# A change to a kernel

A Trainium2 kernel in raw Bass. Each change is traced through the code before it is run; then its result is given, and at the end why.

## The inputs

From the reference program:

~~~python
D_MODEL = 2048
BATCH = 1
SEQ = 256
DEPTH = 1
CHUNK = 64
D_MIX = D_MODEL
D_A = D_MIX // 2
D_B = D_MIX - D_A
GROUP_DIM = 64
N_GROUPS_A = D_A // GROUP_DIM
N_GROUPS_B = D_B // GROUP_DIM
CONV_A_WIDTH = 3
CONV_B_WIDTH = 31
D_IN = 3 * D_A + 2 * D_B
D_FF = 4 * D_MODEL
EPS = 1e-6
HEAD_DIM = 128
H_A = 4
H_B = 6
H_C = 6
N_HEADS = H_A + H_B + H_C
H_SOFT = H_B + H_C
MIX_WIDTH = N_HEADS * HEAD_DIM
N_BRANCH = 3
D_FF_2 = -(-(8 * D_MODEL) // (3 * 256)) * 256
Q_BLOCK = 128
MOBA_BLOCK = 256
MOBA_TOPK = 3
MOBA_Q_CHUNK = 32
DILATIONS = ((128, 1), (512, 4), (2048, 16))
BAND_BLOCK = 128
N_BUCKETS = 32
MAX_DISTANCE = 2048
RMS_EPS = 1e-6
NEG_INF = -1e30
_drawn_inputs = setup_inputs
def setup_inputs(seed=0):
    out = dict(first_inputs(seed))
    for name, value in second_inputs(seed + 1).items():
        if name != "x":
            out[name + "_2"] = value
    return out
def setup_inputs(seed=0):
    import zlib
    import numpy as np
    out = dict(_drawn_inputs(seed))
    spreads = {}
    factors = {'ln_b_gain': 5.358,
     'ln_b_bias': 6.458,
     'mix_post_gain': 3.519,
     'mlp_pre_gain': 4.043,
     'mlp_post_gain': 4.452,
     'g_mix_2': 8.0,
     'q_gain_2': 8.0,
     'k_gain_2': 8.0,
     'g_ffn_2': 6.31}
    for name, (base, spread) in spreads.items():
        noise = np.random.default_rng([zlib.crc32(name.encode()), seed]).standard_normal(out[name].shape)
        drawn = base * np.exp(spread * noise) if base else spread * noise
        out[name] = __import__('jax').numpy.asarray(drawn.astype(out[name].dtype))
    for name, factor in factors.items():
        out[name] = (out[name] * factor).astype(out[name].dtype)
    return out
~~~

## The kernel

This version passes the check below. Parts that the changes do not touch are left out, as marked.

~~~python
from contextlib import ExitStack
import concourse.bass as bass
import numpy as np
from concourse import mybir
F32 = mybir.dt.float32
F32R = mybir.dt.float32r
U16 = mybir.dt.uint16
ACT = mybir.ActivationFunctionType
ALU = mybir.AluOpType
AX = mybir.AxisListType
P = 128
D = 2048
S = 256
TT = S // P
W = 512
NCH = D // W
RING = 4
KS = 2
KT = D // P
SPU = KT // KS
EPS = 1e-6
D_A = D // 2
K_A, K_B = 3, 31
# ... lines 24 to 40 left out
U_IN, U_OUT, U_MLP, U_QK, U_V, U_G0, U_B0, U_J, U_OUT2, U_FF = 0, 10, 14, 18, 26, 30, 33, 36, 54, 58
MLP_BLOCKS = FF1 // D
FF_PAIRS, FF_SLOTS = (4, 4, 3), (SPU, SPU, 6)
FORM_TILE = {"B11": 0, "T2": 0, "T3": 1, "B21": 2, "B22": 3, "T1": 4, "T4": 4}
SUMS = ("T1", "T2", "T3", "T4")
UP = ("B11", (0, 2), "T2", (0, 3), "T3", (0, 4), "T1", (0, 5), "B21", (0, 6), "T4", (0, 7), "B22",
      (1, 2), (1, 3), (1, 4), (1, 5), (1, 6), (1, 7))
DOWN = ("B11", (0, 2), "T2", (0, 3), "T3", (1, 2), "T1", (1, 3), "B21", (0, 4), "T4", (0, 5), "B22",
        (1, 4), (1, 5), (0, 6), (0, 7), (1, 6), (1, 7))
QUAD = len(UP)
class Schedule:
    def __init__(self):
        self.kind, self.loads, self.pair, self.quads, self.stage = [], 0, {}, [], {}
    def plain(self, n):
        for _ in range(n):
            self.kind.append((None, self.loads, None))
            self.loads += 1
    def begin(self, name):
        self.stage[name] = len(self.kind)
    def pair_of_units(self, name, order):
        self.pair[name] = len(self.kind)
        if order is None:
            self.plain(2 * SPU)
            return
        for step in order:
            if isinstance(step, str):
                self.kind.append((step, None, len(self.quads)))
            else:
                self.plain(1)
        self.quads.append(name)
def schedule():
    plan = Schedule()
# ... lines 73 to 76 left out
    for b in range(MLP_BLOCKS):
        for i in range(2):
            plan.pair_of_units(("up", b, i), None if (b, i) == (0, 0) else UP)
        for i in range(2):
            plan.pair_of_units(("down", b, i), None if (b, i) == (MLP_BLOCKS - 1, 1) else DOWN)
    for name, n in (("qk", 64), ("v", 32), ("g0", 24), ("b0", 8), ("j", 96), ("out2", 32)):
        plan.begin(name)
        plan.plain(n)
    plan.begin("ff")
# ... lines 86 to 93 stand in the diff
USE = {r: g for g, (form, r, _) in enumerate(KIND) if form is None}
# ... lines 95 to 100 stand in the diff
S_X, S_YA, S_YB, S_N1, S_MLP, S_N2, S_O, S_M, S_N3, S_FF = 0, 8, 12, 16, 24, 56, 64, 80, 88, 96
K_QK, K_ATT = 8, 24
X_MLP, X_QK, X_M, X_N3, X_FF = 0, 16, 24, 28, 32
IN_COLS = [3 * D_A, 4 * D_A, 3 * D_A + W, 4 * D_A + W, D_A, 2 * D_A, D_A + W, 2 * D_A + W, 0, W]
SSUM = (0, 2, 5, 7, 10, 12, 14)
ATT_SLOTS = (7, 11, 15, 18, 22, 25, 27, 30, 32, 35, 37, 39, 42, 44, 47, 49, 52, 54)
BR_SLOTS = (H_STICK // KS, H_BLOCK // KS, H_DIL // KS)
def build_program(nc, t):
    ctx = ExitStack()
    with ctx:
# ... lines 111 to 121 left out
        a_hi = at("a_hi", 48, [P, KT, S], F32R)
        a_lo = at("a_lo", 64, [P, KT, S], F32R)
        b_hi = at("b_hi", 80, [P, KT, S], F32R)
        b_lo = at("b_lo", 96, [P, KT, S], F32R)
# ... lines 126 to 132 left out
        wide = at("wide", 112, [P, TT, NCH, W])
# ... lines 134 to 146 left out
        planes, planesT, joined = {}, {}, {}
        for stage, kb in (("ff", 144), ("qk", 176), ("mix", 112)):
# ... lines 149 to 152 left out
        x_hi = at("x_hi", 176, [P, 4, KS, P], F32R)
        x_lo = at("x_lo", 180, [P, 4, KS, P], F32R)
        x_val = at("x_val", 176, [P, 2 * KS, S])
        x_sum = at("x_sum", 180, [P, 4, KS, P])
        xd_hi = at("xd_hi", 184, [P, 4, KS, P], F32R)
        xd_lo = at("xd_lo", 207, [P, 4, KS, P], F32R)
        xd_sum = at("xd_sum", 207, [P, 4, KS, P])
        parts = at("parts", 211, [P, 4, W])
# ... lines 161 to 165 left out
        ev = at("ev", 188, [P, 2, TT, W])
        zz = at("zz", 196, [P, TT, W])
# ... lines 168 to 197 left out
        acc = ps("acc", [P, 2, TT, W])
# ... lines 199 to 206 left out
        slot_used = sem("slot_used")
        evacuated = sem("evacuated")
# ... lines 209 to 212 left out
        z_ready = sem("z_ready")
        planes_ready = sem("planes_ready")
        planes_turned = sem("planes_turned")
        join_done = sem("join_done")
        ev_read = sem("ev_read")
# ... lines 218 to 241 left out
        h_ready = sem("h_ready")
# ... lines 243 to 256 left out
        folded = sem("folded")
# ... lines 258 to 269 left out
        x_step = sem("x_step")
        x_hi_ok = sem("x_hi_ok")
        x_ok = sem("x_ok")
        e1_out = sem("e1_out")
        u2_made = sem("u2_made")
        u3_made = sem("u3_made")
        mixed = sem("mixed")
        unit0_out = sem("unit0_out")
        unit1_out = sem("unit1_out")
        parts_added = sem("parts_added")
        rectified = sem("rectified")
        silu_done = sem("silu_done")
# ... lines 282 to 290 left out
        w_dn2 = t["w_down_2"][0].rearrange("(k p) n -> p k n", p=P)
# ... lines 292 to 327 left out
        def _(sp):
            loads = [0]
            def load(src):
                r = loads[0]
                if r >= RING:
                    sp.wait_ge(lo_ready, USE[r - RING] + 1)
                sp.dma_start(raw[:, r % RING, 0:src.shape[1]], src).then_inc(landed[r % RING], 16)
                loads[0] += 1
            def ks(s):
                return slice(KS * s, KS * s + KS)
            def turn_planes(n, stage):
                if stage == "ff" and n:
                    sp.wait_ge(join_done, 2 * n)
                for tk in range(TT):
                    sp.wait_ge(planes_ready, 2 * n + tk + 1)
                    sp.dma_start(
                        planesT[stage].rearrange("p t k s -> p (t k) s")[:, :, tk * P:(tk + 1) * P],
                        planes[stage][:, tk].rearrange("p t c -> p (t c)"), transpose=True
                    ).then_inc(planes_turned, 16)
# ... lines 347 to 359 left out
            for u in range(10):
# ... lines 361 to 369 left out
                if u == 1:
# ... lines 371 to 373 left out
                    sp.dma_start(cols[:, KT:3 * P], t["cols"][:, KT:3 * P]).then_inc(cols_in, 16)
                    sp.dma_start(ident[:, :], t["ident"]).then_inc(ident_in, 16)
            for j in range(NCH // 2):
                for i in range(2 * SPU):
                    part, unit, s = i // SPU, i // RING % 2, i % RING
                    c0 = (2 * j + unit) * W
                    load(w_out[:, ks(part * RING + s), c0:c0 + W])
            def load_block(q, tile, src):
                if q == 0:
                    sp.wait_ge(slot_used, G_MLP)
                    sp.wait_ge(h_ready, NCH)
# ... lines 385 to 391 stand in the diff
                sp.dma_start(quad_raw[:, tile], src).then_inc(quad_in[tile], 16)
            def pair_src(name, unit, s):
                stage, b, i = name
                if stage == "up":
                    c0 = b * D + (2 * i + unit) * W
                    return w_up[:, ks(s), c0:c0 + W]
# ... lines 398 to 409 stand in the diff
                    blocks = {k + 3: tile for k, tile in blocks.items()}
                for k, (unit, s) in enumerate(steps):
                    for stage, n in turns.get(k, ()):
                        turn_planes(n, stage)
                    load(pair_src(name, unit, s))
                    if following in QUADS and k in blocks:
                        tile = blocks[k]
                        load_block(QUADS.index(following), tile, pair_src(following, tile % 2, tile // 2))
            mlp_pairs = [(stage, b, i) for b in range(MLP_BLOCKS) for stage in ("up", "down")
                         for i in range(2)]
            for name, following in zip(mlp_pairs, mlp_pairs[1:] + [None]):
                stage, b, i = name
                x, turns = X_MLP + b * NCH, {}
                if (stage, i) == ("up", 1):
                    turns = {0: [("ff", x)], 6: [("ff", x + 1)]} if b == 0 else {
                        3: [("ff", x)], 9: [("ff", x + 1)]}
                if (stage, i) == ("down", 0):
                    turns = {3: [("ff", x + 2)], 9: [("ff", x + 3)]}
# ... lines 428 to 442 left out
            for j in range(1, NCH):
                for b in range(3):
                    for s in range(SPU):
                        if (b, s) == (1, 1):
                            turn_planes(X_M + j - 1, "mix")
                        c0 = (3 + b) * D + j * W
                        load(w_in2[:, ks(s), c0:c0 + W])
                for s in range(SPU):
                    load(w_br[:, ks(s), j * W:(j + 1) * W])
            for j in range(NCH):
                for s in range(SPU):
                    if (j, s) == (1, 1):
                        turn_planes(X_M + 3, "mix")
# ... lines 456 to 477 stand in the diff
            for tk in range(TT):
                sp.wait_ge(h_ready, 4 * NCH + tk)
                sp.dma_start(out_v[:, tk, NCH - 1], h[:, tk, NCH - 1]).then_inc(out_stored, 16)
            sp.wait_ge(out_stored, 16 * (NCH + 1))
        @block.tensor
        def _(pe):
            def slots(g0, u, s_from, s_to, hi, lo, split0=None, n=SPU, k0=0, pair=0, row=None):
                if s_from == 0 and not (isinstance(u, int) and u < 2):
                    pe.wait_ge(evacuated, u - 1)
                for s in range(s_from, s_to):
                    if row is not None:
                        pe.wait_ge(row_lo, row)
                    elif split0 is not None:
                        pe.wait_ge(split_lo, split0 + s + 1)
                    pe.wait_ge(lo_ready, g0 + (s + 1))
                    ring = (g0 + s) % RING
                    for k in range(KS):
                        if row is not None and k:
                            pe.wait_ge(split_lo, split0 + 1)
# ... lines 497 to 505 left out
                    mm.then_inc(slot_used, 1)
            def by_tile(g0, s_from, n, pair):
                for tk in range(TT):
                    for s in range(s_from, n):
                        pe.wait_ge(lo_ready, g0 + (s + 1))
                        for k in range(KS):
                            xh, xl = (part[:, KS * s + k, tk * P:(tk + 1) * P]
                                      for part in (b_hi, b_lo))
                            wh, wl = (w[:, (g0 + s) % RING, k, :] for w in (w_hi, w_lo))
                            nc.tensor.matmul(acc[:, pair, tk, :], xh, wl, start=False, stop=False)
                            nc.tensor.matmul(acc[:, pair, tk, :], xh, wh, start=False, stop=False)
                            mm = nc.tensor.matmul(acc[:, pair, tk, :], xl, wh, start=False,
                                                  stop=s == n - 1 and k == KS - 1)
                    mm.then_inc(slot_used, 1)
            def turn(src, need, free=None, banks=turn_banks[0], need1=None):
                pe.wait_ge(*need)
                for g in range(2):
                    if g and need1 is not None:
                        pe.wait_ge(*need1)
                    if free is not None:
                        pe.wait_ge(free[0], free[1] + g)
                    for k in range(2):
                        for tk in range(TT):
                            c = (2 * g + k) * P
                            to = (banks[2 * g + k][:, tk * P:(tk + 1) * P] if len(banks) == 4 else
                                  banks[g][:, (2 * k + tk) * P:(2 * k + tk + 1) * P])
                            tr = nc.tensor.transpose(
                                to,
                                src[:, tk, c:c + P], ident[:, :])
                    tr.then_inc(turned, 1)
# ... lines 536 to 613 left out
            def block_product(g, out, x, start, stop):
# ... lines 615 to 621 left out
                mm.then_inc(slot_used, 1)
            def pair_slot(g, unit, s, hi, lo, fresh, last):
                pe.wait_ge(lo_ready, g + 1)
                for k in range(KS):
                    for tk in range(TT):
                        kt, out = KS * s + k, acc[:, unit, tk, :]
                        xh, xl = (part[:, kt, tk * P:(tk + 1) * P] for part in (hi, lo))
                        wh, wl = w_hi[:, g % RING, k, :], w_lo[:, g % RING, k, :]
                        nc.tensor.matmul(out, xh, wl, start=k == 0 and tk in fresh, stop=False)
                        nc.tensor.matmul(out, xh, wh, start=False, stop=False)
                        mm = nc.tensor.matmul(out, xl, wh, start=False,
                                              stop=last and k == KS - 1)
# ... lines 634 to 640 stand in the diff
                def sum_of(n):
                    return sums[0][:, n], sums[1][:, n]
                operand = {"B11": tile(0, 0), "B21": tile(1, 0), "T4": tile(1, 1), "T1": sum_of(0),
                           "T2": sum_of(1), "T3": sum_of(2), "B22": sum_of(3)}
                alone = {"B11": tp[:, 0, :], "T2": tp[:, 1, :], "T3": sc[:, :], "T1": po[:, :]}
                shared = {"B21": (0, 0), "T4": (0, 1), "B22": (1, 0)}
                if split0 is not None:
                    pe.wait_ge(split_lo, split0 + KS)
                pe.wait_ge(e1_out, q)
                pe.wait_ge(u2_made, q)
                pe.wait_ge(u3_made, q)
                pe.wait_ge(mixed, q)
                opened = set()
                for i, step in enumerate(order):
# ... lines 655 to 659 left out
                    unit = shared[step][0] if step in shared else step[0]
                    if not any(bank[0] == unit for bank in opened):
                        pe.wait_ge(unit1_out if unit else unit0_out, q)
                        pe.wait_ge(evacuated, units - 1 + unit)
# ... lines 664 to 668 left out
                    if split0 is not None:
                        pe.wait_ge(split_lo, split0 + step[1] + 1)
# ... lines 671 to 676 left out
            for b in range(MLP_BLOCKS):
# ... lines 678 to 681 left out
                split0 = S_MLP + b * (2 * NCH)
# ... lines 683 to 750 left out
            def branches(g, u, pair0):
                s0 = 0
                for b, n in enumerate(BR_SLOTS):
                    slots(g + s0, u + b, 0, n, b_hi, b_lo, n=n, k0=KS * s0,
                          pair=(pair0 + b) % 2)
# ... lines 756 to 758 left out
            for j in range(1, NCH):
                g, u = G_J - 4 * SPU + j * (4 * SPU), U_J - 6 + j * 6
                for b in range(3):
                    slots(g + b * SPU, u + b, 0, SPU, a_hi, a_lo, pair=b % 2)
                branches(g + 3 * SPU, u + 3, 1)
            for j in range(NCH):
# ... lines 765 to 792 stand in the diff
                form, r, q = KIND[g]
                if form is None:
                    act.wait_ge(landed[r % RING], 16 * (r // RING + 1))
                    src = raw[:, r % RING]
                else:
                    if form in SUMS:
                        act.wait_ge(quad_sum, 4 * q + SUMS.index(form) + 1)
# ... lines 800 to 802 left out
                if g >= RING:
                    act.wait_ge(slot_used, g - RING + 1)
                nc.scalar.activation(w_hi[:, g % RING], src, ACT.Copy).then_inc(hi_ready, 1)
            def uses(g_from, g_to):
                for g in range(g_from, min(g_to, len(KIND))):
                    use(g)
            def ticks(g0, s_from, s_to):
                uses(g0 + s_from, g0 + s_to)
            def evacuate(pair, used, dst, n=None, func=ACT.Copy):
                act.wait_ge(slot_used, used)
                if n is None:
                    nc.scalar.activation(dst, acc[:, pair], func).then_inc(evacuated, 1)
                    return
                for tk in range(TT):
                    a_ = nc.scalar.activation(dst[:, tk], acc[:, pair, tk], func,
                                              scale=rs[:, n, tk:tk + 1])
                a_.then_inc(evacuated, 1)
            def split(turned0, dst, k0, gain0=None, banks=turn_banks[0]):
                for g in range(2):
                    act.wait_ge(turned, turned0 + (g + 1))
                    if gain0 is None:
                        nc.scalar.activation(dst[:, bass.ds(k0 + 2 * g, 2), :].rearrange(
                            "p k s -> p (k s)"), banks[g], ACT.Copy).then_inc(split_hi, 1)
                        continue
                    for k in range(2):
                        kt = k0 + 2 * g + k
                        src = (banks[2 * g + k][:, 0:S] if len(banks) == 4 else
                               banks[g][:, k * S:(k + 1) * S])
                        a_ = nc.scalar.activation(dst[:, kt, :], src, ACT.Copy,
                                                  scale=cols[:, gain0 + kt:gain0 + kt + 1])
                        if kt == 0:
                            a_.then_inc(row_hi, 1)
                    a_.then_inc(split_hi, 1)
# ... lines 836 to 912 left out
            def take_product(i):
                dst, pad, c0 = (gT, K_B - 1, 4 * i) if i < 2 else (cvT, K_A - 1, 4 * (i - 2))
# ... lines 915 to 998 left out
            def lead_copied(q):
                act.wait_ge(slot_used, G_PAIR[QUADS[q]] + 1)
                act.wait_ge(unit0_out, q)
                act.wait_ge(u2_made, q)
                nc.scalar.activation(parts[:, 0], tp[:, 0, :], ACT.Copy).then_inc(e1_out, 1)
# ... lines 1004 to 1200 left out
            for b in range(3):
                z, n = 32 + b * NCH, FF_SLOTS[b]
                def join(c):
                    join_planes(X_FF + b * NCH + c, "ff", (split_lo, S_FF + b * (2 * NCH) + 2 * c))
                def rounded(c):
                    round_joined(X_FF + b * NCH + c, "ff", b_hi, 4 * c)
                def silu_gate(q):
                    act.wait_ge(unit0_out, q + 1)
# ... lines 1209 to 1211 left out
                    a_.then_inc(silu_done, 1)
                for j in range(FF_PAIRS[b]):
                    if (b, j) == (0, 0):
                        for i in range(2):
# ... lines 1216 to 1219 left out
                            else:
                                act.wait_ge(x_step, 4 * (2 + MLP_BLOCKS))
                                nc.scalar.activation(x_hi[:, :], x_sum[:, :], ACT.Copy
                                                     ).then_inc(x_hi_ok, 1)
                            uses(g + 3, g + SPU)
                            act.wait_ge(rs_ok, 6)
                            if i == 0:
                                act.wait_ge(z_ready, z)
                            evacuate(i, G_FF + (i + 1) * SPU, ev[:, i], 5, ACT.Copy if i else ACT.Silu)
                        continue
                    q, g = QUADS.index(("ff", b, j)), G_PAIR["ff", b, j]
# ... lines 1231 to 1236 stand in the diff
                    if j:
# ... lines 1238 to 1265 stand in the diff
                nc.vector.tensor_tensor(quad_raw[:, to], quad_raw[:, one], quad_raw[:, other],
                                        ALU.subtract).then_inc(quad_sum, 1)
            def block_sums(g):
                if g not in SUM_AT:
                    return
                form, q = SUM_AT[g]
                if form == "T1":
# ... lines 1273 to 1279 stand in the diff
                    dve.wait_ge(quad_in[3], 16 * (q + 1))
                    dve.wait_ge(quad_sum, 4 * q + 1)
                    dve.wait_ge(lo_ready, g + 1)
                    block_sum(0, 3, 4)
                elif form == "T3":
# ... lines 1285 to 1302 left out
            def uses(g_from, g_to):
                ticks(0, g_from, min(g_to, len(KIND)))
            def x_sums(n, val, to, ready):
                a11, a21 = val[:, 0:KS, 0:P], val[:, 0:KS, P:S]
                a12, a22 = val[:, KS:2 * KS, 0:P], val[:, KS:2 * KS, P:S]
                dve.wait_ge(*ready)
                nc.vector.tensor_tensor(to[:, 0], a21, a22, ALU.add).then_inc(x_step, 1)
                nc.vector.tensor_tensor(to[:, 2], a11, a21, ALU.subtract).then_inc(x_step, 1)
                dve.wait_ge(x_step, 4 * n + 1)
                nc.vector.tensor_tensor(to[:, 1], to[:, 0], a11, ALU.subtract).then_inc(x_step, 1)
                dve.wait_ge(x_step, 4 * n + 3)
                nc.vector.tensor_tensor(to[:, 3], a12, to[:, 1], ALU.subtract).then_inc(x_step, 1)
            def x_remainders(n, lo, total, hi):
                dve.wait_ge(x_hi_ok, n + 1)
                nc.vector.tensor_tensor(lo[:, :], total[:, :], hi[:, :].bitcast(F32), ALU.subtract
                                        ).then_inc(x_ok, 1)
            def x_values(split0):
                dve.wait_ge(split_hi, split0 + 2)
                dve.wait_ge(split_lo, split0 + 2)
# ... lines 1322 to 1324 left out
            def second_sum(q):
                dve.wait_ge(e1_out, q + 1)
                dve.wait_ge(slot_used, G_PAIR[QUADS[q]] + 3)
                nc.vector.tensor_tensor(parts[:, 1], parts[:, 0], tp[:, 1, :], ALU.add
                                        ).then_inc(u2_made, 1)
            def third_sum(q):
                dve.wait_ge(u2_made, q + 1)
                dve.wait_ge(slot_used, G_PAIR[QUADS[q]] + 5)
                nc.vector.tensor_tensor(parts[:, 2], parts[:, 1], sc[:, :], ALU.add
                                        ).then_inc(u3_made, 1)
            def mix(q):
                dve.wait_ge(u3_made, q + 1)
                dve.wait_ge(slot_used, G_PAIR[QUADS[q]] + 7)
                nc.vector.tensor_tensor(parts[:, 1::2], parts[:, 1:3],
# ... lines 1339 to 1345 stand in the diff
                unit_done(q, unit)
                nc.vector.tensor_tensor(ev[:, unit], acc[:, unit], parts[:, unit::2], ALU.add
                                        ).then_inc(unit1_out if unit else unit0_out, 1)
            def split(split0, hi, lo, k0, gain0=None, banks=turn_banks[0], row=None):
                for g in range(2):
                    if row is None or g:
                        dve.wait_ge(split_hi, split0 + (g + 1))
# ... lines 1353 to 1358 left out
                    for k in range(2):
                        kt = k0 + 2 * g + k
                        if row is not None and g == 0:
                            dve.wait_ge(*((split_hi, split0 + 1) if k else (row_hi, row)))
# ... lines 1363 to 1500 left out
            for u in range(10):
# ... lines 1502 to 1535 left out
                if u >= 8:
                    for g in range(2):
                        dve.wait_ge(turned, T_IN + u + (u - 8) + g + 1)
                        c0 = 4 * (u - 8) + 2 * g
# ... lines 1540 to 1550 left out
                    for g in range(2):
                        c0 = 4 * (u - 8) + 2 * g
# ... lines 1553 to 1619 left out
            dve.wait_ge(ev_read, NCH - 1)
            dve.wait_ge(slot_used, G_MLP)
            nc.vector.tensor_copy(ev[:, 1, 0], acc[:, 1, 1, :]).then_inc(tile_taken, 1)
            dve.wait_ge(tile_taken, 1)
            fourth_chunk(1, ev[:, 1, 0], ev[:, 1, 1], 15, 1)
            def out_gained():
                row = gain[:, (NCH - 1) * W:D].unsqueeze(1).to_broadcast([P, TT, W])
                nc.vector.tensor_tensor(wide[:, :, NCH - 1], acc[:, 1], row, ALU.mult
                                        ).then_inc(evacuated, 1)
                dve.wait_ge(evacuated, U_MLP)
            residual(1, 0, G_MLP, S_N1, G_MLPPRE, out_gained)
            mean_square(2, 23)
            def rows_joined(b, c):
                split_joined(S_MLP + b * (2 * NCH) + 2 * c, "ff", b_hi, b_lo, 4 * c)
            def planes_of(b, c):
                if c:
                    dve.wait_ge(planes_turned, 32 * (X_MLP + b * NCH + c))
# ... lines 1637 to 1645 stand in the diff
                    rows_joined(b, early)
                uses(g + 6, g + 7)
                second_sum(q)
                uses(g + 7, g + 9)
                third_sum(q)
                uses(g + 9, g + 10)
                if tail is not None and (b, tail) != (0, 1):
                    planes_of(b, tail)
                uses(g + 10, g + 12)
                if not down and i == 1:
                    if b:
                        dve.wait_ge(slot_used, G_PAIR["down", b - 1, 1] + QUAD)
# ... lines 1658 to 1662 left out
                if down:
                    dve.wait_ge(mixed, q + 1)
                    wide_add(wide[:, :, 2 * i], parts[:, 0::2]).then_inc(parts_added, 1)
                else:
                    dve.wait_ge(z_ready, 4 + b * NCH + own)
# ... lines 1668 to 1671 left out
                if down:
                    wide_add(wide[:, :, 2 * i + 1], parts[:, 1::2]).then_inc(parts_added, 1)
                uses(g + 17, g + 18)
                if not down and i == 1:
                    x_remainders(b + 1, xd_lo, xd_sum, xd_hi)
                if not down:
                    mix(q)
                uses(g + 18, g + 19)
                if not down:
                    uses(g + 19, g + 23)
# ... lines 1682 to 1696 stand in the diff
                if j == 0:
                    dve.wait_ge(turned, T_N1)
                else:
                    dve.wait_ge(planes_ready, 2 * X_MLP + 2)
                nc.vector.scalar_tensor_tensor(zz[:, :, :], ev[:, j], 0.0, ev[:, j],
                                               ALU.max, ALU.mult).then_inc(z_ready, 1)
                part_planes("ff", zz, (z_ready, 4 + j + 1))
# ... lines 1704 to 1774 left out
            def attend(n):
# ... lines 1776 to 1779 left out
                parts = ((0, S), (S, 3 * P))
# ... lines 1781 to 1851 left out
            def merge(g, u, mstep0, pair0, j):
                s0 = 0
                for b, n in enumerate(BR_SLOTS):
# ... lines 1855 to 1866 left out
                    v.then_inc(*((z_ready, 1) if b == 2 else (mstep, 1)))
# ... lines 1868 to 1878 left out
            for j in range(NCH):
# ... lines 1880 to 1886 left out
                dve.wait_ge(evacuated, U_OUT2 + j + 1)
                nc.vector.tensor_tensor(h[:, :, j], h[:, :, j], ev[:, j % 2], ALU.add
                                        ).then_inc(h_ready, 1)
                part_planes("mix", h[:, :, j], (h_ready, 2 * NCH + j + 1))
            def gated_product(b, j):
                dve.wait_ge(planes_ready, 2 * X_FF + b * (2 * NCH) + 2 * j)
                if (b, j) == (0, 0):
                    dve.wait_ge(evacuated, U_FF + 2)
                    nc.vector.tensor_tensor(zz[:, :, :], ev[:, 0], ev[:, 1], ALU.mult
# ... lines 1896 to 1902 stand in the diff
                                                       ev[:, 0, tk], ALU.mult, ALU.mult)
                v.then_inc(z_ready, 1)
            def to_h(c):
                nc.vector.tensor_tensor(h[:, :, c], h[:, :, c], wide[:, :, c], ALU.add
                                        ).then_inc(folded, 1)
            for b in range(3):
                z, n, last = 32 + b * NCH, FF_SLOTS[b], b == 2
                def lo_of(c):
                    split_joined(S_FF + b * (2 * NCH) + 2 * c, "ff", b_hi, b_lo, 4 * c)
                def planes_of(c):
                    dve.wait_ge(planes_turned, 32 * (X_FF + b * NCH + c))
                    part_planes("ff", zz, (z_ready, z + c + 1))
                for j in range(FF_PAIRS[b]):
# ... lines 1916 to 1939 left out
                    if j:
                        planes_of(j - 1)
                    uses(g + 10, g + 13)
                    mix(q)
                    uses(g + 13, g + 16)
                    unit_evicted(q, 0)
# ... lines 1946 to 1990 stand in the diff
            nc.gpsimd.memset(ones[:, :], 1.0)
            nc.gpsimd.memset(half[:, :], -0.5)
            nc.gpsimd.memset(qexp[:, :, :], -0.5)
# ... lines 1994 to 2013 left out
            pool.wait_ge(h_ready, NCH)
            nc.gpsimd.memset(wide[:, :, :, :], 0.0).then_inc(wide_zero, 1)
            root(2)
            for m in range(H_SOFT):
                pool.wait_ge(slot_used, G_MLP + 2 * SPU * (m + 1))
# ... lines 2019 to 2088 left out
~~~

## The check

Each version is built for the chip and then run in the instruction-level simulator with its race detector on. The run must end, and the outputs must be finite and agree with the reference within bounds. A version can fail by a data race, a semaphore race, a deadlock, NaN or inf, wrong values, a read of memory that it has not written, or a refusal by the build. The simulator fills memory that was never written with NaN and refuses most reads of bytes that still belong to an earlier tile.

## Change 1, to the kernel above

~~~diff
--- before.py
+++ after.py
@@ -86,8 +86,10 @@
     for b in range(3):
         for j in range(FF_PAIRS[b]):
             plan.pair_of_units(("ff", b, j), None if (b, j) == (0, 0) else UP)
-        plan.begin(("ff down", b))
-        plan.plain(NCH * FF_SLOTS[b])
+        for i in range(2 if b < 2 else 0):
+            plan.pair_of_units(("ff down", b, i), DOWN)
+    plan.begin("ff last")
+    plan.plain(NCH * FF_SLOTS[2])
     return plan
 PLAN = schedule()
 KIND, QUADS, G_PAIR = PLAN.kind, PLAN.quads, PLAN.pair
@@ -95,6 +97,7 @@
 G_IN, G_OUT, G_MLP, G_QK, G_V, G_G0, G_B0, G_J, G_OUT2, G_FF = (
     PLAN.stage[n] for n in ("in", "out", "mlp", "qk", "v", "g0", "b0", "j", "out2", "ff"))
 Q_FF = QUADS.index(("ff", 0, 1))
+DOWNS = [name for name in QUADS if "down" in name[0]]
 SUM_AT = {G_PAIR[name] + i: (form, q) for q, name in enumerate(QUADS)
           for form, i in (("T1", -3), ("T2", 0), ("T3", 1), ("T4", 7))}
 T_IN, T_N1, T_N2, T_ATT, T_FF = 0, 12, 20, 28, 32
@@ -385,7 +388,7 @@
                 elif q == Q_FF:
                     sp.wait_ge(slot_used, G_FF)
                 else:
-                    g, order = G_PAIR[QUADS[q - 1]], DOWN if QUADS[q - 1][0] == "down" else UP
+                    g, order = G_PAIR[QUADS[q - 1]], DOWN if "down" in QUADS[q - 1][0] else UP
                     last = ("T2", "T3", "B21", "B22")[tile]
                     sp.wait_ge(lo_ready, g + order.index(last) + 1)
                     sp.wait_ge(quad_sum, 4 * q)
@@ -398,12 +401,15 @@
                 if stage == "down":
                     c0 = (2 * i + unit) * W
                     return w_down[:, b * KT + KS * s:b * KT + KS * s + KS, c0:c0 + W]
+                if stage == "ff down":
+                    c0 = (2 * i + unit) * W
+                    return w_dn2[:, b * KT + KS * s:b * KT + KS * s + KS, c0:c0 + W]
                 c0 = unit * FF2 + b * D + i * W
                 return w_gu[:, ks(s), c0:c0 + W]
             def load_pair(name, following, turns):
                 blocks = {6: 1, 8: 0, 10: 3, 11: 2}
                 if name in QUADS:
-                    order = DOWN if name[0] == "down" else UP
+                    order = DOWN if "down" in name[0] else UP
                     steps = [step for step in order if not isinstance(step, str)]
                 else:
                     steps = [(unit, s) for unit in range(2) for s in range(SPU)]
@@ -456,22 +462,23 @@
                     if j > 1 and s == 0:
                         turn_planes(X_N3 + j - 2, "mix")
                     load(w_out2[:, ks(s), j * W:(j + 1) * W])
-            for b in range(3):
-                x, n = X_FF + b * NCH, FF_SLOTS[b]
-                for j in range(FF_PAIRS[b]):
+            ff_pairs = [name for b in range(3) for name in
+                        [("ff", b, j) for j in range(FF_PAIRS[b])] + [("ff down", b, i) for i in range(2)]]
+            for name, following in zip(ff_pairs, ff_pairs[1:-1]):
+                stage, b, j = name
+                if name == ("ff down", 2, 0):
+                    break
+                x, turns = X_FF + b * NCH, {}
+                if stage == "ff":
                     turns = {9: [("ff", x + j - 1)]} if j else {}
-                    if (b, j) == (0, 0):
-                        turns = {0: [("mix", X_N3 + 2)], SPU: [("mix", X_N3 + 3)]}
-                    following = ("ff", b, j + 1) if j + 1 < FF_PAIRS[b] else None
-                    load_pair(("ff", b, j), following, turns)
-                for i in range(NCH * n):
-                    j, s = i // n, i % n
-                    if b < 2 and i == n:
-                        turn_planes(x + FF_PAIRS[b] - 1, "ff")
-                    load(w_dn2[:, b * KT + KS * s:b * KT + KS * s + KS, j * W:(j + 1) * W])
-                    if b < 2 and i in (17, 20, 23, 26):
-                        name, tile = ("ff", b + 1, 0), {17: 1, 20: 0, 23: 3, 26: 2}[i]
-                        load_block(QUADS.index(name), tile, pair_src(name, tile % 2, tile // 2))
+                elif j == 0:
+                    turns = {9: [("ff", x + NCH - 1)]}
+                if (b, j) == (0, 0) and stage == "ff":
+                    turns = {0: [("mix", X_N3 + 2)], SPU: [("mix", X_N3 + 3)]}
+                load_pair(name, following, turns)
+            for i in range(NCH * FF_SLOTS[2]):
+                j, s = i // FF_SLOTS[2], i % FF_SLOTS[2]
+                load(w_dn2[:, 2 * KT + KS * s:2 * KT + KS * s + KS, j * W:(j + 1) * W])
             for j in range(NCH - 1):
                 sp.wait_ge(h_ready, 3 * NCH + j + 1)
                 sp.dma_start(out_v[:, :, j], h[:, :, j]).then_inc(out_stored, 16)
@@ -634,7 +641,7 @@
                 mm.then_inc(slot_used, 1)
             def quad_pair(name, hi, lo, sums, formed, units, split0=None):
                 q, g = QUADS.index(name), G_PAIR[name]
-                order = DOWN if name[0] == "down" else UP
+                order = DOWN if "down" in name[0] else UP
                 def tile(half_, tk):
                     return (hi[:, KS * half_:KS * half_ + KS, tk * P:(tk + 1) * P],
                             lo[:, KS * half_:KS * half_ + KS, tk * P:(tk + 1) * P])
@@ -765,28 +772,30 @@
                 split0 = S_M if j == 0 else None
                 slots(G_OUT2 + j * SPU, U_OUT2 + j, 0, SPU, m_hi, m_lo, split0=split0, pair=j % 2)
             for b in range(3):
-                n, u = FF_SLOTS[b], U_FF + 2 + b * NCH
                 for j in range(FF_PAIRS[b]):
                     if (b, j) != (0, 0):
-                        quad_pair(("ff", b, j), a_hi, a_lo, (x_hi, x_lo), 2 + MLP_BLOCKS, u)
+                        quad_pair(("ff", b, j), a_hi, a_lo, (x_hi, x_lo), 2 + MLP_BLOCKS, U_FF + 2)
                         continue
                     slots(G_FF, U_FF, 0, SPU, a_hi, a_lo, split0=S_N3)
                     slots(G_FF + SPU, U_FF + 1, 0, SPU, a_hi, a_lo, pair=1)
-                q = QUADS.index(("ff", b, FF_PAIRS[b] - 1))
-                for j in range(NCH):
-                    g, pair = PLAN.stage["ff down", b] + j * n, j % 2
-                    if j < 2:
-                        pe.wait_ge(unit1_out if j else unit0_out, q + 1)
-                    kw = dict(split0=S_FF + b * (2 * NCH) if j == 0 else None, n=n, pair=pair)
-                    slots(g, u + j, 0, 2, b_hi, b_lo, **kw)
-                    if j == 0 and b == 2:
-                        pe.wait_ge(e1_out, q + 1)
-                        pe.wait_ge(u2_made, q + 1)
-                        turn(zz, (z_ready, 32 + b * NCH + FF_PAIRS[b]))
-                    if b == 2 and j == NCH - 1:
-                        by_tile(g, 2, n, pair)
-                    else:
-                        slots(g, u + j, 2, n, b_hi, b_lo, **kw)
+                for i in range(2 if b < 2 else 0):
+                    quad_pair(("ff down", b, i), b_hi, b_lo, (xd_hi, xd_lo), 3 + MLP_BLOCKS + b,
+                              U_FF + 2, S_FF + b * (2 * NCH))
+            n = FF_SLOTS[2]
+            for j in range(NCH):
+                g, u, pair = PLAN.stage["ff last"] + j * n, U_FF + 2 + j, j % 2
+                if j < 2:
+                    pe.wait_ge(unit1_out if j else unit0_out, len(QUADS))
+                kw = dict(split0=None if j else S_FF + 2 * (2 * NCH), n=n, pair=pair)
+                slots(g, u, 0, 2, b_hi, b_lo, **kw)
+                if j == 0:
+                    pe.wait_ge(e1_out, len(QUADS))
+                    pe.wait_ge(u2_made, len(QUADS))
+                    turn(zz, (z_ready, 32 + 2 * NCH + FF_PAIRS[2]))
+                if j == NCH - 1:
+                    by_tile(g, 2, n, pair)
+                else:
+                    slots(g, u, 2, n, b_hi, b_lo, **kw)
         @block.scalar
         def _(act):
             def use(g):
@@ -1231,6 +1240,8 @@
                     uses(g + 4, g + 5)
                     lead_copied(q)
                     uses(g + 5, g + 15)
+                    if j == 2 and b < 2:
+                        act.wait_ge(x_step, 4 * (3 + MLP_BLOCKS + b))
                     if j:
                         join(j - 1)
                     uses(g + 15, g + 16)
@@ -1238,28 +1249,31 @@
                         rounded(j - 1)
                     uses(g + 16, g + 17)
                     silu_gate(q)
-                    uses(g + 17, g + 19 + RING)
-                gd = PLAN.stage["ff down", b]
-                if b == 2:
-                    split(T_FF, b_hi, 4 * (FF_PAIRS[b] - 1))
-                for j in range(NCH):
-                    g = gd + j * n
-                    if j == 0 and b < 2:
-                        uses(g + RING, g + RING + 3)
-                        join(FF_PAIRS[b] - 1)
-                        rounded(FF_PAIRS[b] - 1)
-                        uses(g + RING + 3, g + RING + n)
-                    else:
-                        uses(g + RING, g + RING + n)
-                    if b == 2 and j == NCH - 1:
-                        continue
-                    act.wait_ge(z_ready, z + FF_PAIRS[b])
-                    if j > 1:
-                        if b == 2:
-                            act.wait_ge(h_ready, 3 * NCH + j - 1)
-                        else:
-                            act.wait_ge(ev_read, 4 + b * NCH + (j - 1))
-                    evacuate(j % 2, g + n, ev[:, j % 2])
+                    uses(g + 17, g + 20)
+                    if j == 1 and b < 2:
+                        act.wait_ge(x_step, 4 * (3 + MLP_BLOCKS + b))
+                        nc.scalar.activation(xd_hi[:, :], xd_sum[:, :], ACT.Copy).then_inc(x_hi_ok, 1)
+                    uses(g + 20, g + 19 + RING)
+                for i in range(2 if b < 2 else 0):
+                    q, g = QUADS.index(("ff down", b, i)), G_PAIR["ff down", b, i]
+                    uses(g + 4, g + 5)
+                    lead_copied(q)
+                    uses(g + 5, g + 14)
+                    if i == 0:
+                        join(NCH - 1)
+                    uses(g + 14, g + 15)
+                    if i == 0:
+                        rounded(NCH - 1)
+                    uses(g + 15, g + 19 + RING)
+            split(T_FF, b_hi, 4 * (FF_PAIRS[2] - 1))
+            for j in range(NCH - 1):
+                g = PLAN.stage["ff last"] + j * n
+                uses(g + RING, g + RING + n)
+                act.wait_ge(z_ready, z + FF_PAIRS[2])
+                if j > 1:
+                    act.wait_ge(h_ready, 3 * NCH + j - 1)
+                evacuate(j % 2, g + n, ev[:, j % 2])
+            uses(g + n + RING, len(KIND))
         @block.vector
         def _(dve):
             def block_sum(to, one, other):
@@ -1273,7 +1287,7 @@
                     dve.wait_ge(quad_in[0], 16 * (q + 1))
                     dve.wait_ge(quad_in[1], 16 * (q + 1))
                     if q:
-                        t4 = (DOWN if QUADS[q - 1][0] == "down" else UP).index("T4")
+                        t4 = (DOWN if "down" in QUADS[q - 1][0] else UP).index("T4")
                         dve.wait_ge(lo_ready, G_PAIR[QUADS[q - 1]] + t4 + 1)
                     block_sum(4, 1, 0)
                 elif form == "T2":
@@ -1339,7 +1353,7 @@
                                         po[:, :].unsqueeze(1).to_broadcast([P, 2, W]), ALU.add
                                         ).then_inc(mixed, 1)
             def unit_done(q, unit):
-                order = DOWN if QUADS[q][0] == "down" else UP
+                order = DOWN if "down" in QUADS[q][0] else UP
                 dve.wait_ge(slot_used, G_PAIR[QUADS[q]] + order.index((unit, SPU - 1)) + 1)
                 dve.wait_ge(*((mixed, q + 1) if unit else (u3_made, q + 1)))
             def unit_evicted(q, unit):
@@ -1637,9 +1651,19 @@
                 part_planes("ff", zz, (z_ready, 4 + b * NCH + c + 1))
             def wide_add(to, what):
                 return nc.vector.tensor_tensor(to, to, what, ALU.add)
+            def down_out(name, q, g):
+                i, n = name[2], 2 * DOWNS.index(name)
+                uses(g + 19, g + 21)
+                unit_done(q, 0)
+                dve.wait_ge(parts_added, n + 1)
+                wide_add(wide[:, :, 2 * i], acc[:, 0]).then_inc(unit0_out, 1)
+                uses(g + 21, g + 23)
+                unit_done(q, 1)
+                dve.wait_ge(parts_added, n + 2)
+                wide_add(wide[:, :, 2 * i + 1], acc[:, 1]).then_inc(unit1_out, 1)
             def quad_segment(name, early, tail, own):
                 b, i = name[1:]
-                down = name[0] == "down"
+                down = "down" in name[0]
                 q, g = QUADS.index(name), G_PAIR[name]
                 uses(g + 4, g + 6)
                 if early is not None:
@@ -1682,15 +1706,7 @@
                     dve.wait_ge(z_ready, 4 + b * NCH + own)
                     unit_evicted(q, 1)
                     return
-                n = 4 * b + 2 * i
-                uses(g + 19, g + 21)
-                unit_done(q, 0)
-                dve.wait_ge(parts_added, n + 1)
-                wide_add(wide[:, :, 2 * i], acc[:, 0]).then_inc(unit0_out, 1)
-                uses(g + 21, g + 23)
-                unit_done(q, 1)
-                dve.wait_ge(parts_added, n + 2)
-                wide_add(wide[:, :, 2 * i + 1], acc[:, 1]).then_inc(unit1_out, 1)
+                down_out(name, q, g)
             uses(G_MLP + 2 * RING, G_MLP + SPU + RING)
             for j in range(2):
                 dve.wait_ge(evacuated, U_MLP + j + 1)
@@ -1896,7 +1912,7 @@
                                             ).then_inc(z_ready, 1)
                     return
                 q = QUADS.index(("ff", b, j))
-                dve.wait_ge(silu_done, q - Q_FF + 1)
+                dve.wait_ge(silu_done, sum(name[0] == "ff" for name in QUADS[:q + 1]))
                 dve.wait_ge(unit1_out, q + 1)
                 for tk in range(TT):
                     v = nc.vector.scalar_tensor_tensor(zz[:, tk], ev[:, 1, tk], rs[:, 5, tk:tk + 1],
@@ -1946,45 +1962,64 @@
                     uses(g + 16, g + 17)
                     if j:
                         lo_of(j - 1)
-                    uses(g + 17, g + 20)
+                    uses(g + 17, g + 18)
+                    if j == 1 and b < 2:
+                        if b:
+                            dve.wait_ge(slot_used, G_PAIR["ff down", b - 1, 1] + QUAD)
+                        x_sums(2 + MLP_BLOCKS + b, joined["ff"], xd_sum,
+                               (join_done, 2 * (X_FF + b * NCH + 1)))
+                    uses(g + 18, g + 20)
                     if last and j < 2:
                         to_h(2 * j)
                     uses(g + 20, g + 22)
                     if last and j < 2:
                         to_h(2 * j + 1)
+                    if j == 1 and b < 2:
+                        x_remainders(2 + MLP_BLOCKS + b, xd_lo, xd_sum, xd_hi)
                     uses(g + 22, g + 23)
                     unit_evicted(q, 1)
-                gated_product(b, FF_PAIRS[b] - 1)
-                if last:
-                    split(S_FF + b * (2 * NCH) + 2 * (FF_PAIRS[b] - 1), b_hi, b_lo,
-                          4 * (FF_PAIRS[b] - 1))
-                else:
-                    planes_of(FF_PAIRS[b] - 1)
                 if b == 0:
                     dve.wait_ge(wide_zero, 2)
-                for j in range(NCH):
-                    g = PLAN.stage["ff down", b] + j * n
-                    if j == 0 and not last:
-                        uses(g + RING, g + RING + 3)
-                        lo_of(FF_PAIRS[b] - 1)
-                        uses(g + RING + 3, g + RING + n)
-                    else:
-                        uses(g + RING, g + RING + n)
-                    if last and j == NCH - 1:
-                        dve.wait_ge(folded, NCH)
-                        for tk in range(TT):
-                            dve.wait_ge(slot_used, g + 2 + tk + 1)
-                            nc.vector.tensor_tensor(h[:, tk, j], h[:, tk, j], acc[:, j % 2, tk, :],
-                                                    ALU.add).then_inc(h_ready, 1)
-                        break
-                    dve.wait_ge(evacuated, U_FF + 2 + b * NCH + j + 1)
-                    if last:
-                        dve.wait_ge(folded, j + 1)
-                        nc.vector.tensor_tensor(h[:, :, j], h[:, :, j], ev[:, j % 2], ALU.add
+                for i in range(2 if b < 2 else 0):
+                    name = ("ff down", b, i)
+                    q, g = QUADS.index(name), G_PAIR[name]
+                    uses(g + 4, g + 6)
+                    if i == 0:
+                        gated_product(b, NCH - 1)
+                    uses(g + 6, g + 7)
+                    second_sum(q)
+                    uses(g + 7, g + 9)
+                    third_sum(q)
+                    uses(g + 9, g + 10)
+                    if i == 0:
+                        planes_of(NCH - 1)
+                    uses(g + 10, g + 15)
+                    mix(q)
+                    uses(g + 15, g + 16)
+                    if i == 0:
+                        lo_of(NCH - 1)
+                    dve.wait_ge(mixed, q + 1)
+                    wide_add(wide[:, :, 2 * i], parts[:, 0::2]).then_inc(parts_added, 1)
+                    uses(g + 16, g + 18)
+                    wide_add(wide[:, :, 2 * i + 1], parts[:, 1::2]).then_inc(parts_added, 1)
+                    uses(g + 18, g + 19)
+                    down_out(name, q, g)
+            gated_product(2, FF_PAIRS[2] - 1)
+            split(S_FF + 2 * (2 * NCH) + 2 * (FF_PAIRS[2] - 1), b_hi, b_lo, 4 * (FF_PAIRS[2] - 1))
+            for j in range(NCH):
+                g = PLAN.stage["ff last"] + j * n
+                uses(g + RING, g + RING + n)
+                if j == NCH - 1:
+                    dve.wait_ge(folded, NCH)
+                    for tk in range(TT):
+                        dve.wait_ge(slot_used, g + 2 + tk + 1)
+                        nc.vector.tensor_tensor(h[:, tk, j], h[:, tk, j], acc[:, j % 2, tk, :], ALU.add
                                                 ).then_inc(h_ready, 1)
-                    else:
-                        nc.vector.tensor_tensor(wide[:, :, j], wide[:, :, j], ev[:, j % 2], ALU.add
-                                                ).then_inc(ev_read, 1)
+                    break
+                dve.wait_ge(evacuated, U_FF + 2 + j + 1)
+                dve.wait_ge(folded, j + 1)
+                nc.vector.tensor_tensor(h[:, :, j], h[:, :, j], ev[:, j % 2], ALU.add
+                                        ).then_inc(h_ready, 1)
         @block.gpsimd
         def _(pool):
             nc.gpsimd.memset(mean_w[:, :], 1.0 / D_A).then_inc(mean_set, 1)
~~~

### Trace

1. The hunks in order.
   - Schedule: "ff down" for b=0,1 becomes two DOWN pairs each; "ff last" keeps 4*6 plain slots.
   - `DOWNS`, plus `"down" in name[0]` in the SP, PE and DVE order choices.
   - SP: `pair_src` gains "ff down", and the load loop is rewritten (`raw`, `quad_raw`, `planesT`).
   - PE: `quad_pair` on `b_hi`, `xd_hi`, `xd_lo`; "ff last" stands alone.
   - ACT: writes `xd_hi`, waits on `x_step`, joins chunk 3 inside the down pair; the evacuations for b<2 go.
   - DVE: `down_out` factored out, `silu_done` count, `x_sums` and `x_remainders` for `xd_sum`, sums into `wide`, last loop.

2. Schedule lengths. UP and DOWN each hold 7 names and 12 tuples, so `QUAD` = 19. DOWN positions: B11 0, T2 2, T3 4, (1,2) 5, T1 6, (1,3) 7, B21 8, (0,4) 9, T4 10, (0,5) 11, B22 12, (1,4) 13, (1,5) 14, (0,6) 15, (0,7) 16, (1,6) 17, (1,7) 18. ACT's and DVE's ff pairs end at `g + 23`, which is the next pair's `g + 4`, where the down code starts. No slot is skipped or used twice.

3. Does the SP `zip` drop or add a pair? `ff_pairs` has 6+6+5 = 17 names and `ff_pairs[1:-1]` has 15, so names 0 to 14 are loaded, ending with ("ff",2,2). Its follower ("ff down",2,0) is not in `QUADS`, so no block is loaded for it. The 24 last loads follow, matching `plan.plain(NCH * FF_SLOTS[2])`. The order matches KIND. Rows for b=1 end at k-tile 31 and the last at 32+11 = 43, within 5632/128 = 44.

4. Down-pair counters. `DOWNS` holds 7 MLP quads, since ("down",3,1) is plain, so `n = 2 * DOWNS.index(name)` equals the old `4*b + 2*i` for them: ("down",3,0) gives 12. ("ff down",0,0) gives 14, after 7*2 printed increments; it waits 15 then 16. Each new quad increments `e1_out`, `u2_made`, `u3_made`, `mixed`, `unit0_out` and `unit1_out` once, so waits by q hold. `silu_done`: ("ff",0,1) wants 1; ("ff",1,0) wants 4, the down quads being excluded. That agrees with one increment per `silu_gate`.

5. `evacuated`. Pair ("ff",0,0) leaves U_FF+2. `quad_pair` with `units = U_FF + 2` waits U_FF+1 and U_FF+2, always met afterwards. The last loop has `u = U_FF + 2 + j` and waits U_FF+1+j: j=2 needs U_FF+3, made by evacuation 0, and j=3 needs U_FF+4. DVE waits U_FF+3+j. For j=0 and 1 the bank release comes from `unit0_out` and `unit1_out` at `len(QUADS)`. These close.

6. `x_step` numbering. With MLP_BLOCKS = 4 (D_FF = 4*D_MODEL), n=0 serves up, 1 to 4 the downs, 5 the ff pairs: ACT's wait of 24 agrees. New n = 6 and 7; ACT waits 28 and 32, DVE waits `x_hi_ok` 7 and 8, PE receives `formed` 7 and 8. They agree.

7. Could `joined["ff"]` be overwritten while `x_sums` reads it? Chunk 0 is joined by ACT at j=1. DVE reads it after `uses(g + 17, g + 18)`, waiting on `(join_done, 2 * (X_FF + b * NCH + 1))`. ACT's next write, `join(1)` at j=2, is preceded by `act.wait_ge(x_step, 4 * (3 + MLP_BLOCKS + b))`, which covers all four sums. Closed.

8. Could the `xd` tiles still be read by PE? For b=1, DVE waits `slot_used` at `G_PAIR["ff down", 0, 1] + QUAD`, and ACT's `xd_hi` write follows `x_step`. For b=0 the earlier MLP readers are far behind. `xd_hi` spans 184 to 188 KiB and `xd_lo` 207 to 211; `ev` starts at 188 and `parts` at 211. Neighbours in lines 161 to 197 are left out; apart from `xd_sum`, placed on the bytes of `xd_lo`, nothing printed overlaps in this phase.

9. Deadlock around `xd_hi`? ACT waits after use g+19; DVE reaches `x_sums` after use g+17, whose hi parts exist. `x_remainders` comes after use g+21, which ACT supplies only after issuing the `xd_hi` copy. No cycle.

10. Chunk 3 inside the down pair. DVE multiplies after use g+5 and writes planes after use g+9. SP turns them before plain load 9. Load 8 needs load 4, (0,4) at position 9, already split. The block loads after loads 6 and 8 need T3, T2 and `quad_sum` 4*q; T4's sum is at g+7, also done. ACT joins after position 13; DVE stops at position 14 until ACT continues, and ACT needs only SP's turn, which needs only planes already written. PE first reads s=6 at position 15, after `split_lo` split0+7. The chain ends.

11. Next-quad blocks: the T1 sum sits at position 16 and needs tiles 1 and 0, loaded after loads 6 and 8, before the turn. Tile 3 follows load 10, whose ring wait is (1,4) at position 13. No loop back.

12. `parts` reuse. `lead_copied` waits `unit0_out` q, and DVE issues that increment only after `parts_added` n+1, so the read of `parts[:, 0::2]` is finished. `second_sum` overwrites `parts[:, 1]` after the wait for n+2. The Trainium skill warns that Vector program order does not make read-after-write safe; here `mixed`, `parts_added` and the unit semaphores supply waits.

13. `wide`. The wait for `wide_zero` 2 stays before the first down sum. `to_h` at b=2 reads chunks after `unit0_out`/`unit1_out` passed through PE back to DVE's `slot_used` waits. GpSimd's second memset is in left-out lines.

14. Removed waits: `ev_read` protected `ev` as a down staging buffer for b<2, and that staging is gone. The last loop keeps `z_ready` z+3 = 43 and `h_ready`; `z` and `n` hold their b=2 values. DVE reads PSUM `acc` as one of the two inputs in `wide_add`, which the Trainium skill allows.

15. `b_hi` chunk 0 for b=1 is rewritten after ACT uses position 15 of ("ff",1,1), so `slot_used` covers every down matmul of b=0. Closed.

16. Weighing: no fault appears. The riskiest new access is `x_sums` on `joined["ff"]`, closed by the `x_step` wait before `join(1)`. What remains is unseen tenants of the `xd` ranges and the extra rounding of two more levelled products, a form the MLP downs already use. The forecast is a pass.

Verdict before the run: it passes the check (chance of passing: 85 in 100).

### Result

The version passed the check. It also gave the right result on a Trainium2 chip.

## Why change 1 passed

A near version deadlocked:

~~~text
DeadlockException: Deadlock detected!
simulate(): machine quiescent with 40 timeline(s) still parked — deadlock:
  core 0 I-12637: parked on SemWait { wait: SyncWait { sync_type: semaphore, id: 105, ant_name: Some("lo_ready"), wait_mode: sem_ge_imm, wait_value: Some(803), wait_reg: None }, receive_overhead_ns: 29 }
  core 0 I-126
~~~

From that version to this one:

~~~diff
--- before.py
+++ after.py
@@ -1913,5 +1913,5 @@
                     return
                 q = QUADS.index(("ff", b, j))
-                dve.wait_ge(silu_done, q - Q_FF + 1)
+                dve.wait_ge(silu_done, sum(name[0] == "ff" for name in QUADS[:q + 1]))
                 dve.wait_ge(unit1_out, q + 1)
                 for tk in range(TT):
~~~

The easiest place to break is the count in `gated_product`. `silu_done` rises once per `silu_gate`, and only "ff" quads run that. This change puts "ff down" quads into `QUADS` between them, so a distance from `Q_FF` no longer counts gates.

`sum(name[0] == "ff" for name in QUADS[:q + 1])` skips them: ("ff",1,0) gives 4, after the three gated quads of b=0.

The near version kept `q - Q_FF + 1`. With Q_FF = 14 and q = 19 it waits for 6, but only four gates precede it. The fifth belongs to ("ff",1,1), later on a path that itself needs the Vector engine, so 6 cannot come.

The message fits. Taking 80 and 32 slots for the first two stages (their schedule lines are left out), ("ff",1,1) starts at slot 796. `lo_ready` 803 is slot 802, its position 6. Vector stopped after position 5, where the printed down code also calls `gated_product`. The parked waiter shown is likely the tensor engine's wait for that T1 slot; its engine is not named.

The rule, from the code: a wait value must count the increments actually made.

The trace in hindsight. The forecast was right. Step 4 decided it: "("ff",1,0) wants 4, the down quads being excluded" is exactly the line the near version lacked, and the recount gives 3 + 1 = 4. The DOWN positions, the 15 loaded pairs, the `x_step` values 28 and 32 and the `z_ready` value 43 recount correctly. Steps 8 and 13 leaned on left-out lines for neighbours of the `xd` tiles and the second memset of `wide`, and step 16 left the rounding of the new products open. The simulator pass settles these for the simulator's run; the chip run gave the right result too.

To carry over. When new entries join a list whose index differences serve as semaphore wait values, recount each such wait against the increments made, first at an entry after the inserted ones.
